# A change to a kernel

A Trainium2 kernel in raw Bass. Each change is traced through the code before it is run; then its result is given, and at the end why.

## The inputs

From the reference program:

~~~python
D_MODEL = 1024
BATCH = 1
SEQ = 256
DEPTH = 2
M_HEADS = 4
M_HEAD_DIM = 64
M_WIDTH = M_HEADS * M_HEAD_DIM
A_HEADS = 8
A_HEAD_DIM = 64
A_WIDTH = A_HEADS * A_HEAD_DIM
S_GROUPS = 16
S_GROUP_DIM = 16
S_WIDTH = S_GROUPS * S_GROUP_DIM
S_STATE = 64
D_MIX = M_WIDTH + A_WIDTH + S_WIDTH
CONV_K = 4
M_CHUNK = 64
MOBA_BLOCK = 256
MOBA_TOPK = 3
MOBA_QCHUNK = 32
ROPE_THETA = 500000.0
ROPE_DIM = A_HEAD_DIM // 4
N_GROUPS = 4
EXPERTS_PER_GROUP = 8
N_EXPERTS = N_GROUPS * EXPERTS_PER_GROUP
EXPERT_TOPK = 2
D_EXPERT = 512
DISPATCH_BLOCK = 128
EPS = 1e-6
COL_SIZES = [M_WIDTH, M_WIDTH, M_WIDTH, M_WIDTH, M_HEADS, M_HEADS,
             A_WIDTH, A_WIDTH, A_WIDTH,
             S_WIDTH]
D_IN = int(sum(COL_SIZES))
COL_SPLITS = [int(c) for c in np.cumsum(COL_SIZES)[:-1]]
kernel_name = "hymba_style_mlstm_moba_s5_hmoe"
F32 = jnp.float32
~~~

The reference program's inputs, by name, type and shape:

~~~text
x: float32 [1, 256, 1024]
norm1_g: float32 [2, 1024]
w_in: float32 [2, 1024, 2824]
m_bias_i: float32 [2, 4]
m_bias_f: float32 [2, 4]
m_conv_w: float32 [2, 4, 512]
m_conv_b: float32 [2, 512]
m_out_g: float32 [2, 4, 64]
a_q_g: float32 [2, 64]
a_k_g: float32 [2, 64]
a_out_g: float32 [2, 8, 64]
s_a_re: float32 [2, 16, 64]
s_a_im: float32 [2, 16, 64]
s_b_re: float32 [2, 16, 64, 16]
s_b_im: float32 [2, 16, 64, 16]
s_c_re: float32 [2, 16, 16, 64]
s_c_im: float32 [2, 16, 16, 64]
s_d: float32 [2, 16, 16]
s_log_dt: float32 [2, 16]
s_glu_w: float32 [2, 256, 256]
s_glu_b: float32 [2, 256]
s_out_g: float32 [2, 16, 16]
w_out: float32 [2, 1024, 1024]
norm2_g: float32 [2, 1024]
r_group_w: float32 [2, 1024, 4]
r_group_b: float32 [2, 4]
r_expert_w: float32 [2, 1024, 32]
r_expert_b: float32 [2, 32]
e_w_gate: float32 [2, 32, 1024, 512]
e_w_up: float32 [2, 32, 1024, 512]
e_w_down: float32 [2, 32, 512, 1024]
~~~

## The kernel

This version passes the check below. Parts that the changes do not touch are left out, as marked.

~~~python
import math
from contextlib import ExitStack
import numpy as np
import concourse.bass as bass
from concourse import mybir
L = 2
T = 256
D = 1024
P = 128
NT = T // P
KD = D // P
DIN = 2824
MH, AH, HD = 4, 8, 64
SG, SH, SS = 16, 16, 64
ST = SG * SS // P
NE, DE = 32, 512
KF = DE // P
UT = 32
PAIR = 2 * UT
# ... lines 20 to 23 left out
EPS = 1e-6
# ... lines 25 to 34 left out
C_IDENT = 0
# ... lines 36 to 46 left out
C_EPS = C_P + 1
C_MHALF = C_EPS + 1
NC = C_MHALF + 2
R_CW, R_CB, R_MG, R_AG, R_SG, R_SD, R_GB, R_LR, R_LI, R_DT = 0, 16, 20, 22, 26, 28, 30, 32, 40, 48
NR = 56
def constants():
# ... lines 53 to 68 left out
    c[:, C_GID:C_GID + NE] = np.arange(NE) // 8
    c[:, C_P] = p
    c[:, C_EPS] = EPS
    c[:, C_MHALF:C_MHALF + 2] = -0.5
    return c
def build(nc, out, consts, x, norm1_g, w_in, m_bias_i, m_bias_f, m_conv_w, m_conv_b, m_out_g, a_q_g, a_k_g, a_out_g,
          s_a_re, s_a_im, s_b_re, s_b_im, s_c_re, s_c_im, s_d, s_log_dt, s_glu_w, s_glu_b, s_out_g, w_out, norm2_g,
          r_group_w, r_group_b, r_expert_w, r_expert_b, e_w_gate, e_w_up, e_w_down):
    with ExitStack() as ctx:
        def sb(name, shape, dt=F32):
            return ctx.enter_context(nc.sbuf_tensor(name, shape, dt))
        def sem(name):
            return ctx.enter_context(nc.semaphore(name))
        ring = sb("ring", [P, NTILE, TILE])
        flat = ring[:, :, :].rearrange("p q n -> p (q n)")
        def over(tile, o, shape):
            n = math.prod(shape)
            names = " ".join(f"x{i}" for i in range(len(shape)))
            sizes = {f"x{i}": n for i, n in enumerate(shape)}
            return ring[:, tile, o:o + n].rearrange(f"p ({names}) -> p {names}", **sizes)
        cst = sb("cst", [P, NC])
        xres = sb("xres", [P, NT, D])
        xs = sb("xs", [P, NT, D])
        hT = sb("hT", [P, KD, T])
        mixT = sb("mixT", [P, KD, T])
        rows = mixT[0:R_DT, 4, 0:P]
# ... lines 95 to 100 stand in the diff
        bc = sb("bc", [P, 2, 2, P])
        bi = sb("bi", [MH, 2])
        qk = over(5, 0, (NT, 2, 512))
        qkT = over(5, 2048, (2, 4, T))
        av = sb("av", [P, NT, 512])
        scr = sb("scr", [P, 1024])
        conv = over(4, 0, (4, T + 3))
        qkm = over(4, 1040, (4, T))
        vm = sb("vm", [P, NT, T])
        so = sb("so", [P, NT, T])
        tab = over(3, 0, (2, ST, T))
        uT = sb("uT", [P, 2, T])
        bT = sb("bT", [P, 4, P])
        cT = sb("cT", [P, 4, P])
        gr = over(4, 2064, (6, T))[0:MH]
        small = sb("small", [P, 202])
# ... lines 117 to 129 stand in the diff
        probT = hT[:, 4:8, :].rearrange("p (b a) t -> p b (a t)", b=2)
        work = hT[:, :, :].rearrange("p k t -> p (k t)")
        xTe = work[:, 0:512].rearrange("p (k s) -> p k s", k=KD)
# ... lines 133 to 135 left out
        es = work[:, 1536:1792]
        hx = work[:, 1792:2048]
        hit = scr[:, 0:128].rearrange("p (j s) -> p j s", j=NT)
        hitw = scr[:, 128:384].rearrange("p (j h s) -> p j h s", j=NT, h=2)
        rows_g = mixT[:, 6:8, :].rearrange("p k t -> p (k t)")
        hit2 = scr[:, 384:640].rearrange("p (a j s) -> p a j s", a=2, j=NT)
        rt = so[:, :, :].rearrange("p j n -> p (j n)")
        rv = vm[:, :, :].rearrange("p j n -> p (j n)")
        PS = ctx.enter_context(nc.psum_tensor("PS", [P, 8, 512], F32))
        ident = cst[:, C_IDENT:C_IDENT + P]
        ones = cst[:, C_ONES:C_ONES + P]
# ... lines 147 to 162 stand in the diff
        s_dr = sem("log_steps_spread")
        s_pcp = sem("columns_turned")
        s_pc = sem("columns_ready")
# ... lines 166 to 214 left out
        s_pv = sem("a_values")
# ... lines 216 to 236 left out
        s_op = sem("out_product")
        s_rp = sem("router_logits")
        s_rg = sem("router_group")
        s_rge = sem("router_group_exp")
        s_rv = sem("router_top")
        s_rve = sem("router_top_exp")
# ... lines 243 to 249 stand in the diff
        s_gs0 = sem("first_rows_copied")
        s_rT0 = sem("first_rows_turned")
        s_xte0 = sem("first_xT_ready")
# ... lines 253 to 255 left out
        s_rT = sem("pair_rows_turned")
        s_xte = sem("pair_xT_ready")
# ... lines 258 to 270 left out
        def sc(o, n=ST):
            return small[:, o:o + n]
        ss, rs = sc(0, 2), sc(2, 2)
# ... lines 274 to 293 left out
        sh = rt[:, 142:146].rearrange("p (a j) -> p a j", a=2)
# ... lines 295 to 315 left out
        def wchunk(c):
            w = sum(n for _, n in CH[c])
            t = (6, 7, 8, 0, 1, 2)[c]
            return ring[:, t, 0:KD * w].rearrange("p (k n) -> p k n", k=KD)
        wout = flat[:, 6 * TILE:8 * TILE].rearrange("p (k n) -> p k n", k=KD)
        NLOAD = 3 * NE
# ... lines 322 to 328 left out
        def at(ap, l):
            return ap[bass.ds(l, 1)]
        block = ctx.enter_context(nc.Block())
        def wait_apart(eng, s, value):
            if isinstance(value, int):
                eng.wait_ge(s, value)
                return
            value = eng.to_reg(value)
            eng.wait_ge(s_cst, 16)
            eng.wait_ge(s, value)
        QK_BANK = (1, 2, 3, 1)
        def unit(u):
            if u < 2:
# ... lines 342 to 355 stand in the diff
            row(R_LI, at(s_a_im, l).rearrange("l (i a) s -> (l i) (a s)", a=2), ST)
            par(ldt[:, 0:2], at(s_log_dt, l).rearrange("l (i a) -> (l i) a", a=2))
            row(R_CW, at(m_conv_w, l).rearrange("l j (c p) -> (l j c) p", p=P), 16)
            row(R_CB, at(m_conv_b, l).rearrange("l (c p) -> (l c) p", p=P), 4)
            row(R_MG, at(m_out_g, l).rearrange("l (c h) d -> (l c) (h d)", h=2), 2)
            row(R_AG, at(a_out_g, l).rearrange("l (c h) d -> (l c) (h d)", h=2), 4)
# ... lines 362 to 380 stand in the diff
                t = n % NTILE
                sp.dma_start(ring[:, t, :], we_v[kind_of(n)][bass.ds(pairs_on * 2 + (l * NE + expert_of(n)), 1)][0]
                             ).then_inc(s_tile[t], 16)
            def load_chunk(c, l):
                a = 0
# ... lines 386 to 392 stand in the diff
                wait_apart(sp, s_pj, 12 * l + 4)
                sp.dma_start(wout, at(wo_v, l)[0]).then_inc(s_wo, 16)
                wait_apart(sp, s_pj, 12 * l + 6)
                load_matrix(l, 8)
                for n in range(3):
                    wait_apart(sp, s_pj, 12 * l + (8 + 2 * n))
                    load_matrix(l, n)
                wait_apart(sp, s_mixm, l + 1)
                load_matrix(l, 4)
                wait_apart(sp, s_xr, ST * l + ST)
                wait_apart(sp, s_xi, ST * l + ST)
                load_matrix(l, 3)
                wait_apart(sp, s_onT, 2 * l + 2)
                load_matrix(l, 5)
                wait_apart(sp, s_op, 2 * l + 2)
                load_matrix(l, 6)
# ... lines 409 to 415 stand in the diff
                    done = sp.value_load(ctl[0:1, bass.ds(i3 * 3 + (C_PASS + 1 + i), 1)], min_val=1, max_val=L * MAXN)
                    wait_apart(sp, s_used[kind_of(n - NTILE)], done)
                with sp.Fori(0, 4) as i3:
# ... lines 419 to 426 left out
                if not last:
                    for c in range(6):
                        if (NLOAD + c) % 2:
                            tile_free(NLOAD + c)
# ... lines 431 to 437 stand in the diff
            r = slice(4 * hf, 4 * hf + 4)
            tt = cst[:, C_T:C_T + T].unsqueeze(1).broadcast_to([P, 4, T])
            s, c = tab[:, 1, r, :], tab[:, 0, r, :]
            eng.tensor_tensor(s, tt, phih[:, r].unsqueeze(2).broadcast_to([P, 4, T]), ALU.mult)
            eng.drain()
            eng.tensor_scalar(c, s, ROUND, -ROUND, ALU.add, ALU.add)
            eng.drain()
            eng.tensor_tensor(s, s, c, ALU.subtract)
            eng.tensor_tensor(tmp, tt, phil[:, r].unsqueeze(2).broadcast_to([P, 4, T]), ALU.mult)
            eng.drain()
            eng.tensor_tensor(s, s, tmp, ALU.add)
            eng.drain()
            eng.tensor_scalar(c, s, ROUND, -ROUND, ALU.add, ALU.add)
            eng.drain()
            eng.tensor_tensor(s, s, c, ALU.subtract)
            eng.drain()
            eng.tensor_scalar(c, s, 0.25, None, ALU.add)
            eng.drain()
            eng.tensor_scalar(tmp, c, ROUND, -ROUND, ALU.add, ALU.add)
            eng.drain()
            return eng.tensor_tensor(c, c, tmp, ALU.subtract)
# ... lines 459 to 469 stand in the diff
                    b = i % 2
                    pool.wait_ge(s_bu, ST * l + (i + 1))
                    if i >= 2:
                        pool.wait_ge(s_xr, ST * l + (i - 1))
# ... lines 474 to 478 left out
                def turn_out(i):
                    b = i % 2
                    pool.wait_ge(s_zi, ST * l + (i + 1))
# ... lines 482 to 488 left out
                for i in range(ST):
                    if i + 1 == ST // 2:
                        pool.wait_ge(s_tab, 2 * l + 2)
# ... lines 492 to 527 stand in the diff
                act.activation(mag, t0, ACT.Exp).then_inc(s_mag, 1)
                act.wait_ge(s_pj, 12 * l + 1)
                act.copy(uT[:, :, :].rearrange("p a n -> p (a n)"), PS[:, 0, :]).then_inc(s_uT, 1)
                act.wait_ge(s_cvz, l + 1)
                for c in range(2):
                    act.wait_ge(s_pj, 12 * l + (3 + c))
                    act.copy(conv[:, 2 * c:2 * c + 2, 3:T + 3],
                             PS[:, 2 + c, :].rearrange("p (a t) -> p a t", a=2)).then_inc(s_cv, 1)
                act.wait_ge(s_cTp, l + 1)
                act.copy(cT[:, :, :].rearrange("p a n -> p (a n)"), PS[:, 5, :]).then_inc(s_cT, 1)
                act.wait_ge(s_gf, l + 1)
                act.activation(gr[:, 2, :], gr[:, 1, :], ACT.Exp)
                act.drain()
                act.activation(gr[:, 2, :], gr[:, 2, :], ACT.Ln, bias=1.0).then_inc(s_gl, 1)
                for j in range(NT):
                    act.wait_ge(s_pj, 12 * l + (5 + j))
                    act.copy(vm[:, j, :], PS[:, j, 0:256]).then_inc(s_vm, 1)
                    act.activation(so[:, j, :], PS[:, j, 256:512], ACT.Exp, scale=-1.0).then_inc(s_oe, 1)
                act.wait_ge(s_cy, l + 1)
                act.activation(scr[:, :], qkm[:, :, :].rearrange("p c t -> p (c t)"), ACT.Exp,
                               scale=-1.0).then_inc(s_ce, 1)
                for a in range(2):
                    for j in range(NT):
                        act.wait_ge(s_pj, 12 * l + (7 + 2 * a + j))
                        act.copy(qk[:, j, a, :], PS[:, 2 * (1 - a) + j, :]).then_inc(s_aq, 1)
                    if a == 0:
                        for hf, ready in enumerate((s_fracv, s_frac)):
                            r = slice(4 * hf, 4 * hf + 4)
# ... lines 556 to 561 stand in the diff
                    return act.activation(out_, out_, ACT.Exp, scale=-0.5)
                def copy_bu(i):
                    act.wait_ge(s_bup, ST * l + (i + 1))
                    if i >= 2:
                        act.wait_ge(s_y, ST * l + (i - 1))
                    act.copy(bu[:, i % 2, :, :].rearrange("p c t -> p (c t)"), PS[:, 6, :]).then_inc(s_bu, 1)
                act.wait_ge(s_gT, l + 1)
                act.activation(emt, aT[:, :, 1, :], ACT.Exp).then_inc(s_fl, 1)
                act.wait_ge(s_bTp, l + 1)
                act.copy(bT[:, :, :].rearrange("p a n -> p (a n)"), PS[:, 6, :]).then_inc(s_bT, 1)
                copy_bu(0)
                for h in range(MH):
# ... lines 574 to 576 left out
                    act.activation(dec[:, h % 2, 0:256], PS[:, 4, 0:256], ACT.Exp, bias=aT[:, 0, 0, h:h + 1])
                    act.activation(dec[:, h % 2, 256:384], PS[:, 4, 256:384], ACT.Exp,
                                   bias=aT[:, 1, 0, h:h + 1]).then_inc(s_de, 1)
                    if h == 0:
                        act.wait_ge(s_qn, l + 1)
                        rms(qss, qss, HD).then_inc(s_qr, 1)
                    copy_bu(1 + h)
                for j in range(NT):
                    act.wait_ge(s_pj, 12 * l + (11 + j))
                    act.copy(av[:, j, :], PS[:, 2 + j, :]).then_inc(s_av, 1)
                act.wait_ge(s_msq, l + 1)
                rms(mss, mss, HD).then_inc(s_mrs, 1)
                copy_bu(5)
                for u in range(6):
# ... lines 591 to 594 left out
                    for i, h in enumerate(hs):
                        last = act.activation(prob[:, u % 2, w * i:w * i + w], PS[:, u % 2, w * i:w * i + w], ACT.Exp,
                                              bias=amx[:, j, h:h + 1], scale=0.125,
                                              accum_out=ars[:, j, h:h + 1])
# ... lines 599 to 602 left out
                act.activation(scr[:, 512:1024], scr[:, 512:1024], ACT.Exp, scale=-1.5957691216057308).then_inc(s_gx, 1)
                for j in range(NT):
                    act.wait_ge(s_osq, 2 * l + (j + 1))
                    rms(oss[:, j, :], oss[:, j, :], HD).then_inc(s_ors, 1)
                act.wait_ge(s_glu, l + 1)
                for c in range(2):
                    last = act.activation(scr[:, 512 + T * c:512 + T * c + T], PS[:, 6, T * c:T * c + T], ACT.Exp,
                                          bias=ngb[:, c:c + 1], scale=-1.0)
                last.then_inc(s_glx, 1)
                act.wait_ge(s_ym, l + 1)
# ... lines 613 to 625 stand in the diff
                with act.Fori(0, total) as q:
                    one_pass(p0 + q)
        @block.vector
        def _(dve):
# ... lines 630 to 661 stand in the diff
                                        ALU.mult)
                V.drain()
                for h in range(2):
                    last = V.tensor_tensor(hitw[:, :, h, :], hit2[:, 0], hit2[:, 1], ALU.add)
                last.then_inc(s_hw, 1)
                V.tensor_scalar(sw, sw, -float(PAIR), None, ALU.add)
                hits(s_hit)
                dve.wait_ge(s_eg, n + 1)
                V.tensor_scalar(es, es, 1.0, None, ALU.add)
                V.drain()
                V.reciprocal(es, es)
                V.drain()
                V.tensor_tensor(es, es, PS[:, 1, 0:256], ALU.mult)
                V.drain()
                dve.wait_ge(s_ud, n + 1)
# ... lines 677 to 695 stand in the diff
                    for c in range(2):
                        last = V.scalar_tensor_tensor(cm[:, r, c], msk, sign,
                                                      cmat[:, r, c, :].unsqueeze(1).broadcast_to([P, 2, SS]),
# ... lines 699 to 701 left out
                lr, li = pc[:, R_LR:R_LR + ST], pc[:, R_LI:R_LI + ST]
# ... lines 703 to 717 left out
                V.tensor_scalar(gf, PS[0:MH, 1, 256:512], bi[:, 1:2], None, ALU.add)
                V.tensor_scalar(ga, PS[0:MH, 1, 0:256], bi[:, 0:1], None, ALU.add)
# ... lines 720 to 754 left out
                V.tensor_tensor(qf, qf, scr[:, :], ALU.mult).then_inc(s_qkm, 1)
# ... lines 756 to 763 left out
                def turn_in(i):
                    b = i % 2
                    dve.wait_ge(s_bu, ST * l + (i + 1))
                    if i >= 2:
                        dve.wait_ge(s_xi, ST * l + (i - 1))
# ... lines 769 to 775 left out
                def turn_out(i):
                    b = i % 2
                    dve.wait_ge(s_wi, ST * l + (i + 1))
# ... lines 779 to 913 left out
                def turned(u):
                    dve.wait_ge(s_pTp, 6 * l + (u + 1))
                    if u >= 2:
                        dve.wait_ge(s_pv, 6 * l + (u - 1))
                    V.tensor_copy(probT[:, u % 2, :], PS[:, 2 + u % 2, :]).then_inc(s_pT, 1)
                def heads(j):
                    dve.wait_ge(s_pv, 6 * l + (2 if j == 0 else 6))
# ... lines 921 to 931 left out
                    V.tensor_tensor(o, o, bcast(oss[:, j, :], HD), ALU.mult).then_inc(s_on, 1)
# ... lines 933 to 950 left out
                dve.wait_ge(s_y, ST * l + ST)
                dve.wait_ge(s_xi, ST * l + ST)
# ... lines 953 to 972 left out
                for c in range(2):
                    dve.wait_ge(s_onT, 2 * l + (c + 1))
                    for i in range(2):
                        last = V.tensor_scalar(mixT[:, 2 + 2 * c + i, :], PS[:, 2 + c, T * i:T * i + T],
# ... lines 977 to 987 left out
                for c in range(2):
                    last = V.scalar_tensor_tensor(mixT[:, 6 + c, :], y_[:, T * c:T * c + T],
                                                  pc[:, R_SG + c:R_SG + c + 1], e_[:, T * c:T * c + T], ALU.mult, ALU.mult)
                last.then_inc(s_mixs, 1)
# ... lines 992 to 1000 stand in the diff
                V.memset(gl8, -3.0e38)
                V.drain()
# ... lines 1003 to 1009 left out
                V.tensor_tensor(pex, lg[:, :, 0:4], gmx[:, :, 0:1].broadcast_to([P, NT, 4]), ALU.subtract).then_inc(s_rg, 1)
# ... lines 1011 to 1013 left out
                gid = cst[:, C_GID:C_GID + NE].unsqueeze(1).broadcast_to([P, NT, NE])
                V.tensor_tensor(elp, gid, gsel.broadcast_to([P, NT, NE]), ALU.not_equal)
# ... lines 1016 to 1058 left out
                V.tensor_tensor_scan(pend, cst[:, C_ONES:C_ONES + NPAIR], npass, 0.0, ALU.mult, ALU.add)
# ... lines 1060 to 1063 left out
                V.tensor_scalar(pst[:, :, 1], pst[:, :, 0], float(PAIR), float(UT), ALU.mult, ALU.add)
                V.tensor_scalar(pst[:, :, 0], pst[:, :, 0], float(PAIR), None, ALU.mult)
                V.drain()
                V.tensor_tensor(rnk, rnk, rv[:, 160:192].unsqueeze(1).broadcast_to([P, NT, NE]), ALU.add)
# ... lines 1068 to 1071 left out
                V.tensor_reduce(sh.rearrange("p a j -> p (a j)"), rtm.rearrange("p a j n -> p (a j) n"), X, ALU.add)
# ... lines 1073 to 1075 left out
                V.tensor_copy(sw, sh)
# ... lines 1077 to 1081 left out
                V.drain()
                V.tensor_copy(past[:, 0:1], upr[:, NPAIR - 1:NPAIR])
                V.tensor_copy(ctl[:, C_PASS + 1:C_PASS + 1 + NPAIR], upr).then_inc(s_ctl, 1)
# ... lines 1085 to 1115 stand in the diff
                for k in range(KD):
                    for h in range(2):
                        r = slice(64 * h, 64 * h + 64)
                        last = pe.matmul(PS[r, 0, PAIR * k:PAIR * k + PAIR], rows_g[r, k::KD], ident[r, r], start=True,
                                         stop=True)
                last.then_inc(ready, 1)
# ... lines 1122 to 1128 left out
            def one_pass(l, n, i, i3):
                def weights(kind):
                    for u in range(2):
                        t, count = arrivals(l, 6 * i + 2 * kind + u)
                        wait_apart(pe, s_tile[t], i3 * 32 + count)
                        yield ring[:, t, :]
                def in_product(kind, bank):
                    w = [t.rearrange("p (k n c) -> p k n c", k=KD, c=KF) for t in weights(kind)]
                    for k in range(KD):
                        for h in range(2):
                            for u in range(2):
                                o = 64 * h + UT * u
                                last = pe.matmul(PS[o:o + UT, bank, 0:256], xTe[:, k, UT * u:UT * u + UT],
                                                 w[u][:, k, :, 2 * h:2 * h + 2], start=k == 0, stop=k == KD - 1)
                    last.then_inc(s_used[kind], 1)
                pe.wait_ge(s_xte, n + 1)
                in_product(0, 1)
                combine(n, False)
                in_product(1, 2)
                pe.wait_ge(s_hit, n + 1)
                gather(s_gath)
                pe.wait_ge(s_h, n + 1)
                for c in range(2):
                    last = pe.transpose(PS[:, 2, T + P * c:T + P * c + P], hx[:, c::2], ident)
                last.then_inc(s_hps, 1)
                pe.wait_ge(s_hw, n + 1)
                for j in range(NT):
                    last = pe.transpose(PS[:, 1, T + P * j:T + P * j + P],
                                        hitw[:, j, :, :].rearrange("p h s -> p (h s)"), ident)
                last.then_inc(s_wt, 1)
                wait_apart(pe, s_gs, n + 1)
                turn_gathered(s_rT)
                w = [t.rearrange("p (k n) -> p k n", k=KF) for t in weights(2)]
                pe.wait_ge(s_hte, n + 1)
                for c in range(KF):
                    for h in range(2):
                        for u in range(2):
                            o = 64 * h + UT * u
                            hc = 64 * (c // 2) + UT * u
                            last = pe.matmul(PS[o:o + UT, 3, :], hTe[:, c % 2, hc:hc + UT],
                                             w[u][:, c, 512 * h:512 * h + 512], start=c == 0, stop=c == KF - 1)
                last.then_inc(s_dd, 1)
                pe.wait_ge(s_wpt, n + 1)
            pe.sem_inc(s_ys, 1)
            pe.sem_inc(s_xte, 1)
# ... lines 1174 to 1183 stand in the diff
                                         hT[:, k, :], start=k == 0, stop=k == KD - 1)
                    if job:
                        last.then_inc(s_pj, 1)
                def by_token(j, bank, c):
                    for k in range(KD):
                        last = pe.matmul(PS[:, bank, :], hT[:, k, P * j:P * j + P], wchunk(c)[:, k, 0:512],
                                         start=k == 0, stop=k == KD - 1)
                    last.then_inc(s_pj, 1)
                pe.wait_ge(s_win[0], 32 * l + 32)
                by_feature(0, 0, 0, 0, 0, P)
# ... lines 1194 to 1199 stand in the diff
                pe.wait_ge(s_cm, l + 1)
                for i in range(4):
                    last = pe.transpose(PS[:, 5, P * i:P * i + P], scr[:, P * i:P * i + P], ident)
# ... lines 1203 to 1213 left out
                for j in range(NT):
                    for w, r in enumerate((4, 3)):
                        o = 8 * j + 4 * w
                        last = pe.transpose(PS[:, 4, o:o + MH], gr[:, r, P * j:P * j + P], ident[0:MH, 0:MH])
# ... lines 1218 to 1222 left out
                mqk = cst[:, C_MQK:C_MQK + P]
# ... lines 1224 to 1244 left out
                def bu_product(i):
# ... lines 1246 to 1248 left out
                    else:
                        pe.wait_ge(s_bu, ST * l + i)
# ... lines 1251 to 1265 left out
                def y_product(i):
                    m = 32 * (i % 4)
                    pe.wait_ge(s_xr, ST * l + (i + 1))
                    pe.wait_ge(s_xi, ST * l + (i + 1))
# ... lines 1270 to 1336 left out
                def values(u):
                    j, w, hs = unit(u)
                    pe.wait_ge(s_pT, 6 * l + (u + 1))
                    for i, h in enumerate(hs):
                        for k in range(w // P):
                            last = pe.matmul(PS[:, 4 + j, HD * h:HD * h + HD], probT[:, u % 2, w * i + P * k:w * i + P * k + P],
                                             av[:, k, HD * h:HD * h + HD], start=k == 0, stop=k == w // P - 1)
                    last.then_inc(s_pv, 1)
# ... lines 1345 to 1362 left out
                scores(5)
                y_product(7)
                turn_probs(4)
# ... lines 1366 to 1371 stand in the diff
                        last = pe.matmul(PS[:, 6, T * co:T * co + T], gluw[:, ci, P * co:P * co + P],
                                         scr[:, T * ci:T * ci + T], start=ci == 0, stop=ci == 1)
                last.then_inc(s_glu, 1)
                pe.wait_ge(s_on, 2 * l + 2)
                for c in range(2):
                    for i in range(2):
                        for j in range(NT):
                            o = T * i + P * j
                            last = pe.transpose(PS[:, 2 + c, o:o + P], qk[:, j, 0, P * (2 * c + i):P * (2 * c + i) + P],
                                                ident)
                    last.then_inc(s_onT, 1)
                def out_part(j, ks):
                    for n2 in range(2):
                        for k in ks:
                            last = pe.matmul(PS[:, 2 * j + n2, :], mixT[:, k, P * j:P * j + P],
                                             wout[:, k, 512 * n2:512 * n2 + 512], start=k == 0, stop=k == KD - 1)
# ... lines 1388 to 1392 left out
                for c in range(2):
                    last = pe.matmul(PS[:, 7, T * c:T * c + T], cst[:, C_BLK:C_BLK + P], scr[:, 512 + T * c:512 + T * c + T],
# ... lines 1395 to 1398 left out
                for j in range(NT):
                    out_part(j, range(6, KD)).then_inc(s_op, 1)
                zero = cst[32:64, C_SEL:C_SEL + P]
# ... lines 1402 to 1407 stand in the diff
                                         start=k == 0, stop=k == KD - 1)
                last.then_inc(s_rp, 1)
                pe.wait_ge(s_mk, l + 1)
                bef = cst[:, C_BEFORE:C_BEFORE + P]
                pe.matmul(PS[:, 1, 0:NE], bef, mks[:, 0, :], start=True, stop=True)
                pe.matmul(PS[:, 1, NE:2 * NE], ones, mks[:, 0, :], start=True, stop=False)
                pe.matmul(PS[:, 1, NE:2 * NE], bef, mks[:, 1, :], start=False, stop=True)
                pe.matmul(PS[:, 1, 2 * NE:3 * NE], ones, mks[:, 0, :], start=True, stop=False)
                pe.matmul(PS[:, 1, 2 * NE:3 * NE], ones, mks[:, 1, :], start=False, stop=True).then_inc(s_rk, 1)
                pe.wait_ge(s_hit0, l + 1)
                gather(s_gath0)
                pe.wait_ge(s_gs0, l + 1)
                turn_gathered(s_rT0)
                wait_apart(pe, s_ctl, l + 1)
                pe.wait_ge(s_xte0, l + 1)
                def expert_pair(i, i3):
                    passes = pe.value_load(ctl[0:1, bass.ds(i3 * 3 + (C_NP + i), 1)], min_val=1, max_val=MAXN // 2)
                    past_n = pe.value_load(ctl[0:1, bass.ds(i3 * 3 + (C_PASS + i), 1)], min_val=0, max_val=L * MAXN)
                    with pe.Fori(0, passes) as q:
                        one_pass(l, past_n + q, i, i3)
# ... lines 1428 to 1431 left out
                n = pe.value_load(ctl[0:1, C_PASS + NPAIR:C_PASS + NPAIR + 1], min_val=1, max_val=L * MAXN)
# ... lines 1433 to 1451 left out
~~~

## The check

Each version is built for the chip and then run in the instruction-level simulator with its race detector on. The run must end, and the outputs must be finite and agree with the reference within bounds. A version can fail by a data race, a semaphore race, a deadlock, NaN or inf, wrong values, a read of memory that it has not written, or a refusal by the build. The simulator fills memory that was never written with NaN and refuses most reads of bytes that still belong to an earlier tile.

## Change 1, to the kernel above

~~~diff
--- before.py
+++ after.py
@@ -95,6 +95,7 @@
         ldt = mixT[0:ST, 5, 0:2 + P]
         pc = sb("pc", [P, NR])
         qkg = sb("qkg", [P, 2, HD])
+        gT = sb("gT", [P, L, 2, KD])
         rw = sb("rw", [P, KD, 36])
         rb = sb("rb", [P, 36])
         gluw = sb("gluw", [P, 2, T])
@@ -117,13 +118,13 @@
         ctl = sb("ctl", [1, 2 + 2 * NPAIR], I32)
         past = sb("past", [1, 2])
         idx = sb("idx", [P, 2, NT, 8], U32)
-        gains = (mixT[:, 0:4, :].rearrange("p c t -> p (c t)"), av[:, :, :].rearrange("p a n -> p (a n)"))
         bmat = bc[:, 0, :, :].rearrange("p r (i h) -> p r i h", h=SH)
         cmat = bc[:, 1, :, :].rearrange("p r (c s) -> p r c s", s=SS)
         pm = mixT[:, 2:4, :].rearrange("p c n -> p (c n)")[:, 0:384]
         dec = conv[:, :, :].rearrange("p c n -> p (c n)")[:, 0:768].rearrange("p (b n) -> p b n", b=2)
         rnd = mixT[:, 0:4, :]
         bu = xs[:, 0, :].rearrange("p (b c t) -> p b c t", b=2, c=2)
+        diag = xs[:, 0, 0:NT * P].rearrange("p (j n) -> p j n", j=NT)
         zz = xs[:, 1, :].rearrange("p (b c t) -> p b c t", b=2, c=2)
         ptmp = mixT[:, 6:8, :]
         prob = hT[:, 0:4, :].rearrange("p (b a) t -> p b (a t)", b=2)
@@ -147,16 +148,16 @@
         eps = cst[:, C_EPS:C_EPS + 1]
         s_cst = sem("constants_in")
         s_x = sem("x_in")
-        s_gain = [sem(f"gain_in_{i + 1}") for i in range(2)]
-        s_par = sem("small_weights_in")
-        NPAR = 23
+        s_gain = sem("gains_in")
+        s_par = [sem(f"{k}_in") for k in ("rows", "s5_and_head_weights", "router_weights")]
+        NPAR = (10, 9, 4)
         s_win = [sem(f"w_in_{c}") for c in range(6)]
         s_wo = sem("w_out_in")
         s_tile = [sem(f"expert_tile_in_{t}") for t in range(NTILE)]
         s_pj = sem("projected")
         s_ss = sem("square_sums")
-        s_rs = sem("row_scales")
-        s_xs = sem("xs_ready")
+        s_xad = sem("residual_added")
+        s_dg = sem("row_scales_diagonal")
         s_xT = sem("xs_turned")
         s_hTv = sem("hT_by_vector")
         s_hTa = sem("hT_by_scalar")
@@ -243,7 +244,6 @@
         s_mk = sem("masks_ready")
         s_rk = sem("ranks_ready")
         s_ctl = sem("units_ready")
-        s_xf = sem("x_final")
         s_out = sem("stored")
         s_hit0 = sem("first_hits_ready")
         s_gath0 = sem("first_gathered")
@@ -342,14 +342,11 @@
                 return 0, P, range(u, AH, 2)
             h0 = (0, 4, 1, 5)[u - 2]
             return 1, T, range(h0, h0 + 3, 2)
-        def load_gain(eng, l):
-            eng.dma_start(gains[0], at(norm1_g, l)[0:1, :].broadcast_to([P, D])).then_inc(s_gain[0], 16)
         def load_small(eng, l):
-            n = 0
-            def par(dst, src):
-                nonlocal n
-                n += 1
-                eng.dma_start(dst, src).then_inc(s_par, 16)
+            n = [0, 0, 0]
+            def par(dst, src, g=0):
+                n[g] += 1
+                eng.dma_start(dst, src).then_inc(s_par[g], 16)
             def row(r, src, k):
                 par(rows[r:r + k, :], src)
             row(R_LR, at(s_a_re, l).rearrange("l (i a) s -> (l i) (a s)", a=2), ST)
@@ -362,19 +359,21 @@
             row(R_SG, at(s_out_g, l).rearrange("l (c h) d -> (l c) (h d)", h=8), 2)
             row(R_SD, at(s_d, l).rearrange("l (c h) d -> (l c) (h d)", h=8), 2)
             row(R_GB, at(s_glu_b, l).rearrange("l (c p) -> (l c) p", p=P), 2)
+            par(bi[:, 0:1], at(m_bias_i, l).rearrange("l h -> h l"), 1)
+            par(bi[:, 1:2], at(m_bias_f, l).rearrange("l h -> h l"), 1)
             for r, (b, c) in enumerate(((s_b_re, s_c_re), (s_b_im, s_c_im))):
-                par(bmat[:, r], at(b, l).rearrange("l (i a) s h -> (l a s) i h", a=2))
-                par(cmat[:, r], at(c, l).rearrange("l (c g) h s -> (l g h) c s", c=2))
-            par(gluw[:, :, :], at(s_glu_w, l).rearrange("l (c p) n -> (l p) c n", p=P))
-            par(bi[:, 0:1], at(m_bias_i, l).rearrange("l h -> h l"))
-            par(bi[:, 1:2], at(m_bias_f, l).rearrange("l h -> h l"))
-            par(qkg[:, 0, :], at(a_q_g, l).broadcast_to([P, HD]))
-            par(qkg[:, 1, :], at(a_k_g, l).broadcast_to([P, HD]))
-            par(rw[:, :, 0:4], at(r_group_w, l).rearrange("l (p k) n -> (l p) k n", k=KD))
-            par(rw[:, :, 4:36], at(r_expert_w, l).rearrange("l (p k) n -> (l p) k n", k=KD))
-            par(rb[:, 0:4], at(r_group_b, l).broadcast_to([P, 4]))
-            par(rb[:, 4:36], at(r_expert_b, l).broadcast_to([P, NE]))
-            assert n == NPAR, n
+                par(cmat[:, r], at(c, l).rearrange("l (c g) h s -> (l g h) c s", c=2), 1)
+                par(bmat[:, r], at(b, l).rearrange("l (i a) s h -> (l a s) i h", a=2), 1)
+            par(qkg[:, 0, :], at(a_q_g, l).broadcast_to([P, HD]), 1)
+            par(qkg[:, 1, :], at(a_k_g, l).broadcast_to([P, HD]), 1)
+            par(gluw[:, :, :], at(s_glu_w, l).rearrange("l (c p) n -> (l p) c n", p=P), 1)
+            par(rw[:, :, 0:4], at(r_group_w, l).rearrange("l (p k) n -> (l p) k n", k=KD), 2)
+            par(rw[:, :, 4:36], at(r_expert_w, l).rearrange("l (p k) n -> (l p) k n", k=KD), 2)
+            par(rb[:, 0:4], at(r_group_b, l).broadcast_to([P, 4]), 2)
+            par(rb[:, 4:36], at(r_expert_b, l).broadcast_to([P, NE]), 2)
+            assert tuple(n) == NPAR, n
+        def parameters(eng, g, l):
+            eng.wait_ge(s_par[g], 16 * NPAR[g] * (l + 1))
         @block.sync
         def _(sp):
             def load_matrix(l, n, pairs_on=0):
@@ -386,7 +385,6 @@
                 for c0, n in CH[c]:
                     sp.dma_start(wchunk(c)[:, :, a:a + n], at(win_v, l)[0, :, :, c0:c0 + n]).then_inc(s_win[c], 16)
                     a += n
-            load_gain(sp, 0)
             for c in range(6):
                 load_chunk(c, 0)
             def layer(l, last):
@@ -409,7 +407,6 @@
                 load_matrix(l, 7)
                 wait_apart(sp, s_ctl, l + 1)
                 if not last:
-                    load_gain(sp, l + 1)
                     load_small(sp, l + 1)
                 def tile_free(n, i3=0):
                     i = (n - NTILE) // 6
@@ -431,7 +428,7 @@
                         load_chunk(c, l + 1)
             for l in range(L):
                 layer(l, l == L - 1)
-            sp.wait_ge(s_xf, L)
+            sp.wait_ge(s_xad, 2 * NT * L)
             sp.dma_start(out_v, xres[:, :, :]).then_inc(s_out, 16)
             sp.wait_ge(s_out, 16)
         def phases(eng, hf, tmp):
@@ -459,11 +456,7 @@
         @block.gpsimd
         def _(pool):
             pool.wait_ge(s_cst, 16)
-            def rsqrt_rows(n):
-                pool.wait_ge(s_ss, n + 1)
-                pool.tensor_tensor(rs, ss, cst[:, C_MHALF:C_MHALF + 2], ALU.pow).then_inc(s_rs, 1)
             for l in range(L):
-                rsqrt_rows(2 * l)
                 pool.wait_ge(s_phi, l + 1)
                 phases(pool, 1, rnd).then_inc(s_frac, 1)
                 def turn_in(i):
@@ -492,36 +485,53 @@
                     if i + 1 < ST:
                         turn_in(i + 1)
                     turn_out(i)
-                wait_apart(pool, s_pv, 6 * l + 6)
-                pool.dma_start(gains[1], at(norm2_g, l)[0:1, :].broadcast_to([P, D])).then_inc(s_gain[1], 16)
-                rsqrt_rows(2 * l + 1)
         @block.scalar
         def _(act):
             def rows_gathered(gath, gs, n):
                 act.wait_ge(gath, n + 1)
                 act.copy(rows_g, PS[:, 0, :]).then_inc(gs, 1)
-            def rows_turned(gT, xte, n):
-                act.wait_ge(gT, n + 1)
-                act.copy(xTe.rearrange("p k s -> p (k s)"), PS[:, 0, :]).then_inc(xte, 1)
             def one_pass(n):
                 act.wait_ge(s_gd, n + 1)
                 act.activation(es, PS[:, 1, 0:256], ACT.Exp, scale=-1.0).then_inc(s_eg, 1)
                 rows_gathered(s_gath, s_gs, n)
                 act.wait_ge(s_hps, n + 1)
                 act.copy(hTe.rearrange("p c s -> p (c s)"), PS[:, 2, 256:512]).then_inc(s_hte, 1)
-                rows_turned(s_rT, s_xte, n)
                 act.wait_ge(s_dd, n + 1)
                 act.copy(Y, PS[:, 3, :]).then_inc(s_ys, 1)
-            def half_turned(n, j):
+            def normed(l, gi):
+                n = 2 * l + gi
+                if n == 0:
+                    act.wait_ge(s_x, 16)
+                else:
+                    act.wait_ge(s_xad, NT * n - NT + 1)
+                act.activation(scr[:, :], xres[:, 0, :], ACT.Square, accum_out=ss[:, 0:1])
+                for j in range(NT):
+                    if j:
+                        act.wait_ge(s_ss, n + 1)
+                    else:
+                        act.drain()
+                    act.activation(rs[:, j:j + 1], ss[:, j:j + 1], ACT.Ln, bias=eps, scale=1.0 / D)
+                    act.drain()
+                    act.activation(rs[:, j:j + 1], rs[:, j:j + 1], ACT.Exp, scale=-0.5)
+                    act.drain()
+                    act.activation(diag[:, j, :], ident, ACT.Copy, scale=rs[:, j:j + 1]).then_inc(s_dg, 1)
+                act.wait_ge(s_gain, 32 * L)
                 for b in (1, 3):
-                    act.wait_ge(s_xT, 8 * n + 4 * j + b + 1)
-                    act.copy(hT[:, 2 * b:2 * b + 2, :].rearrange("p k t -> p (k t)"), PS[:, b, :]).then_inc(s_hTa, 1)
+                    act.wait_ge(s_xT, 4 * n + b + 1)
+                    for k in (2 * b, 2 * b + 1):
+                        last = act.activation(hT[:, k, :], PS[:, b, T * (k % 2):T * (k % 2) + T], ACT.Copy,
+                                              scale=gT[:, l, gi, k:k + 1])
+                    last.then_inc(s_hTa, 1)
             act.dma_start(cst[:, :], consts).then_inc(s_cst, 16)
             act.dma_start(xres[:, :, :], x_v).then_inc(s_x, 16)
+            for l in range(L):
+                for gi, g in enumerate((norm1_g, norm2_g)):
+                    act.dma_start(gT[:, l, gi, :], at(g, l).rearrange("l (p k) -> (l p) k", k=KD)).then_inc(s_gain, 16)
             load_small(act, 0)
+            act.preload_act_table_set("natural_log_exp_and_others")
             act.wait_ge(s_cst, 16)
             for l in range(L):
-                half_turned(l, 0)
+                normed(l, 0)
                 act.wait_ge(s_pc, l + 1)
                 act.activation(dtc, pc[:, R_DT:R_DT + ST], ACT.Exp).then_inc(s_dt, 1)
                 act.wait_ge(s_lr, l + 1)
@@ -556,6 +566,7 @@
                             act.wait_ge(ready, l + 1)
                             act.activation(tab[:, 0, r, :], tab[:, 0, r, :], ACT.Sin, scale=TURN)
                             act.activation(tab[:, 1, r, :], tab[:, 1, r, :], ACT.Sin, scale=TURN).then_inc(s_tab, 1)
+                        act.preload_act_table_set("natural_log_exp_and_others")
                 def rms(out_, in_, w):
                     act.activation(out_, in_, ACT.Ln, bias=eps, scale=1.0 / w)
                     act.drain()
@@ -613,13 +624,12 @@
                 act.activation(scr[:, 512:1024], PS[:, 7, :], ACT.Ln, bias=eps)
                 act.drain()
                 act.activation(scr[:, 512:1024], scr[:, 512:1024], ACT.Exp, scale=-0.5).then_inc(s_yr, 1)
-                half_turned(l, 1)
+                normed(l, 1)
                 act.wait_ge(s_rg, l + 1)
                 act.activation(pex, pex, ACT.Exp).then_inc(s_rge, 1)
                 act.wait_ge(s_rv, l + 1)
                 act.activation(dif, dif, ACT.Exp).then_inc(s_rve, 1)
                 rows_gathered(s_gath0, s_gs0, l)
-                rows_turned(s_rT0, s_xte0, l)
                 wait_apart(act, s_ctl, l + 1)
                 total = act.value_load(c_tot, min_val=NPAIR, max_val=MAXN - 1)
                 p0 = act.value_load(c_p0, min_val=0, max_val=(L - 1) * (MAXN - 1))
@@ -630,32 +640,31 @@
             V = nc.vector
             V.memset(past[:, :], 0.0)
             V.drain()
-            def norm_rows(n, l, gi):
-                for j in range(NT):
-                    V.tensor_tensor_reduce(xs[:, j, :], xres[:, j, :], xres[:, j, :], 1.0, 0.0, ALU.mult, ALU.add,
-                                           ss[:, j:j + 1])
-                V.drain()
-                V.tensor_scalar(ss, ss, 1.0 / D, EPS, ALU.mult, ALU.add).then_inc(s_ss, 1)
-                dve.wait_ge(s_rs, 2 * l + (gi + 1))
-                dve.wait_ge(s_gain[gi], 16 * l + 16)
-                for j in range(NT):
-                    last = V.scalar_tensor_tensor(xs[:, j, :], xres[:, j, :], rs[:, j:j + 1], gains[gi], ALU.mult, ALU.mult)
-                last.then_inc(s_xs, 1)
+            def bcast(ap, n):
+                return ap.unsqueeze(len(ap.shape)).broadcast_to(list(ap.shape) + [n])
+            def norm_rows(l, gi):
+                n = 2 * l + gi
+                V.tensor_tensor_reduce(xs[:, 1, :], xres[:, 1, :], xres[:, 1, :], 1.0, 0.0, ALU.mult, ALU.add,
+                                       ss[:, 1:2]).then_inc(s_ss, 1)
+                dve.wait_ge(s_gain, 32 * L)
                 for b in (0, 2):
-                    dve.wait_ge(s_xT, 8 * l + (4 * gi + b + 1))
-                    V.tensor_copy(hT[:, 2 * b:2 * b + 2, :].rearrange("p k t -> p (k t)"), PS[:, b, :]).then_inc(s_hTv, 1)
+                    dve.wait_ge(s_xT, 4 * n + b + 1)
+                    V.tensor_tensor(hT[:, 2 * b:2 * b + 2, :], PS[:, b, :].rearrange("p (k t) -> p k t", k=2),
+                                    bcast(gT[:, l, gi, 2 * b:2 * b + 2], T), ALU.mult).then_inc(s_hTv, 1)
+            def rows_turned(l, turned, xte, n):
+                dve.wait_ge(turned, n + 1)
+                V.tensor_tensor(xTe, PS[:, 0, :].rearrange("p (k s) -> p k s", k=KD), bcast(gT[:, l, 1, :], PAIR),
+                                ALU.mult).then_inc(xte, 1)
             iota = cst[:, C_T:C_T + PAIR]
             def hits(ready):
                 for j in range(NT):
-                    V.tensor_scalar(hit[:, j, :], iota, sh[:, 0, j:j + 1], None, ALU.is_equal)
-                V.drain()
-                for j in range(NT):
-                    last = V.scalar_tensor_tensor(hit[:, j, :], iota, sh[:, 1, j:j + 1], hit[:, j, :], ALU.is_equal,
-                                                  ALU.add)
-                last.then_inc(ready, 1)
-                V.drain()
+                    for a in range(2):
+                        V.tensor_scalar(hit2[:, a, j, :], iota, sh[:, a, j:j + 1], rs[:, j:j + 1], ALU.is_equal, ALU.mult)
+                V.drain()
+                V.tensor_tensor(hit, hit2[:, 0], hit2[:, 1], ALU.add).then_inc(ready, 1)
                 V.tensor_scalar(sh, sh, -float(PAIR), None, ALU.add)
-            def one_pass(n):
+                V.drain()
+            def one_pass(l, n):
                 for j in range(NT):
                     for a in range(2):
                         V.tensor_scalar(hit2[:, a, j, :], iota, sw[:, a, j:j + 1], wgt[:, j, a:a + 1], ALU.is_equal,
@@ -677,19 +686,19 @@
                 V.tensor_tensor(hx, es, PS[:, 2, 0:256], ALU.mult).then_inc(s_h, 1)
                 dve.wait_ge(s_wt, n + 1)
                 V.tensor_copy(hitT.rearrange("p j t -> p (j t)"), PS[:, 1, 256:512]).then_inc(s_wpt, 1)
-            def bcast(ap, n):
-                return ap.unsqueeze(len(ap.shape)).broadcast_to(list(ap.shape) + [n])
+                rows_turned(l, s_rT, s_xte, n)
             dve.wait_ge(s_cst, 16)
             dve.wait_ge(s_x, 16)
             for l in range(L):
                 V.memset(conv[:, :, 0:3], 0.0).then_inc(s_cvz, 1)
-                norm_rows(2 * l, l, 0)
-                dve.wait_ge(s_par, l * (16 * NPAR) + 16 * NPAR)
+                norm_rows(l, 0)
+                parameters(dve, 0, l)
                 V.tensor_copy(ldt[:, 2:2 + P].rearrange("i (a s) -> i a s", a=2),
                               ldt[:, 0:2].unsqueeze(2).broadcast_to([ST, 2, SS])).then_inc(s_dr, 1)
                 dve.wait_ge(s_pcp, l + 1)
                 V.tensor_copy(pc[:, :], PS[:, 4, 0:NR]).then_inc(s_pc, 1)
                 V.drain()
+                parameters(dve, 1, l)
                 cm = scr[:, 0:512].rearrange("p (r c a s) -> p r c a s", r=2, c=2, a=2)
                 msk = cst[:, C_CMASK:C_CMASK + P].rearrange("p (a s) -> p a s", a=2)
                 for r, sign in enumerate((1.0, -1.0)):
@@ -992,9 +1001,10 @@
                 for j in range(NT):
                     dve.wait_ge(s_op, 2 * l + (j + 1))
                     V.tensor_tensor(xres[:, j, :], xres[:, j, :],
-                                    PS[:, 2 * j:2 * j + 2, :].rearrange("p b n -> p (b n)"), ALU.add)
-                V.drain()
-                norm_rows(2 * l + 1, l, 1)
+                                    PS[:, 2 * j:2 * j + 2, :].rearrange("p b n -> p (b n)"), ALU.add).then_inc(s_xad, 1)
+                V.drain()
+                norm_rows(l, 1)
+                parameters(dve, 2, l)
                 dve.wait_ge(s_rp, l + 1)
                 V.tensor_tensor(lg, PS[:, 0, 0:128].rearrange("p (j n) -> p j n", j=NT)[:, :, 0:36],
                                 rb[:, :].unsqueeze(1).broadcast_to([P, NT, 36]), ALU.add)
@@ -1085,31 +1095,33 @@
                 wait_apart(dve, s_ctl, l + 1)
                 total = dve.value_load(c_tot, min_val=NPAIR, max_val=MAXN - 1)
                 p0 = dve.value_load(c_p0, min_val=0, max_val=(L - 1) * (MAXN - 1))
-                dve.wait_ge(s_gath0, l + 1)
+                rows_turned(l, s_rT0, s_xte0, l)
                 with dve.Fori(0, total) as q:
-                    one_pass(p0 + q)
+                    one_pass(l, p0 + q)
                 dve.wait_ge(s_moe, l + 1)
                 for j in range(NT):
-                    last = V.tensor_tensor(xres[:, j, :], xres[:, j, :],
-                                           PS[:, 4 + 2 * j:6 + 2 * j, :].rearrange("p b n -> p (b n)"), ALU.add)
-                last.then_inc(s_xf, 1)
+                    V.tensor_tensor(xres[:, j, :], xres[:, j, :],
+                                    PS[:, 4 + 2 * j:6 + 2 * j, :].rearrange("p b n -> p (b n)"), ALU.add).then_inc(s_xad, 1)
                 V.drain()
         @block.tensor
         def _(pe):
             def turn_xs(l, gi):
-                pe.wait_ge(s_xs, 2 * l + (gi + 1))
-                for k in range(KD):
-                    for j in range(NT):
+                n = 2 * l + gi
+                if n == 0:
+                    pe.wait_ge(s_x, 16)
+                for j in range(NT):
+                    pe.wait_ge(s_dg, NT * n + j + 1)
+                    for k in range(KD):
                         o = (k % 2) * T + j * P
-                        last = pe.transpose(PS[:, k // 2, o:o + P], xs[:, j, k::KD], ident)
-                    if k % 2:
-                        last.then_inc(s_xT, 1)
-                pe.wait_ge(s_hTv, 4 * l + (2 * gi + 2))
-                pe.wait_ge(s_hTa, 4 * l + (2 * gi + 2))
+                        last = pe.matmul(PS[:, k // 2, o:o + P], xres[:, j, k::KD], diag[:, j, :], start=True, stop=True)
+                        if j == NT - 1 and k % 2:
+                            last.then_inc(s_xT, 1)
+                pe.wait_ge(s_hTv, 2 * n + 2)
+                pe.wait_ge(s_hTa, 2 * n + 2)
             def gather(ready):
                 for j in range(NT):
                     for h in range(2):
-                        last = pe.matmul(PS[64 * h:64 * h + 64, 0, :], hit[:, j, :], xs[:, j, 512 * h:512 * h + 512],
+                        last = pe.matmul(PS[64 * h:64 * h + 64, 0, :], hit[:, j, :], xres[:, j, 512 * h:512 * h + 512],
                                          start=j == 0, stop=j == NT - 1)
                 last.then_inc(ready, 1)
             def turn_gathered(ready):
@@ -1174,10 +1186,6 @@
             pe.wait_ge(s_cst, 16)
             for l in range(L):
                 turn_xs(l, 0)
-                wait_apart(pe, s_par, l * (16 * NPAR) + 16 * NPAR)
-                pe.transpose(PS[:, 4, 0:R_DT], rows[:, :], ident[0:R_DT, 0:R_DT])
-                wait_apart(pe, s_dr, l + 1)
-                pe.transpose(PS[:, 4, R_DT:NR], ldt[:, 2:2 + P], ident[0:ST, 0:ST]).then_inc(s_pcp, 1)
                 def by_feature(job, bank, half, c, col, m, o=0):
                     for k in range(KD):
                         last = pe.matmul(PS[o:o + m, bank, T * half:T * half + T], wchunk(c)[:, k, col:col + m],
@@ -1194,6 +1202,10 @@
                 by_feature(1, 0, 1, 0, P, P)
                 by_feature(0, 1, 0, 0, 256, MH)
                 by_feature(1, 1, 1, 0, 260, MH)
+                parameters(pe, 0, l)
+                pe.transpose(PS[:, 4, 0:R_DT], rows[:, :], ident[0:R_DT, 0:R_DT])
+                pe.wait_ge(s_dr, l + 1)
+                pe.transpose(PS[:, 4, R_DT:NR], ldt[:, 2:2 + P], ident[0:ST, 0:ST]).then_inc(s_pcp, 1)
                 pe.wait_ge(s_win[1], 16 * l + 16)
                 for c in range(4):
                     by_feature(c % 2, 2 + c // 2, c % 2, 1, P * c, P)
@@ -1366,6 +1378,7 @@
                 values(4)
                 turn_probs(5)
                 values(5)
+                parameters(pe, 1, l)
                 pe.wait_ge(s_z, l + 1)
                 for co in range(2):
                     for ci in range(2):
@@ -1402,6 +1415,7 @@
                 for b in range(4, 8):
                     pe.matmul(PS[:, b, :], zero, cst[32:64, C_T:C_T + 512], start=True, stop=False)
                 turn_xs(l, 1)
+                parameters(pe, 2, l)
                 for j in range(NT):
                     for k in range(KD):
                         last = pe.matmul(PS[:, 0, 64 * j:64 * j + 36], hT[:, k, P * j:P * j + P], rw[:, k, :],
~~~

### Trace

1. Hunks in order.
 - Adds `gT` [P, L, 2, KD]; drops the `gains` aliases; puts `diag` on `xs[:, 0, 0:256]`, the bytes of `bu`.
 - Semaphores: one `s_gain`, three `s_par` with counts (10, 9, 4), new `s_xad` and `s_dg`; `s_rs`, `s_xs`, `s_xf` go.
 - `load_small` is regrouped; sync waits `s_xad` at the end; gpsimd loses its row-scale work and gain load.
 - Scalar gets `normed`, the gain loads and two table preloads, and loses `rows_turned`.
 - Vector: `norm_rows` handles row tile 1 only, the hT copies multiply by `gT`, `hits` scales by `rs`, and `rows_turned` moves here; both residual adds increment `s_xad` per j.
 - Tensor: `turn_xs` becomes matmuls by `diag`, j outermost, banks 0-3; `gather` reads `xres`; the parameter transposes into bank 4 move later.

2. Do the DMA counts meet their waits? Group 0 has nine `row` loads and one `ldt` load: 10. Group 1 has 2 biases, 4 matrices, 2 head gains, 1 `gluw`: 9. Group 2 has 4. The waits of 160, 144 and 64 per layer therefore need every load. `s_gain` gets L * 2 = 4 loads, 64 in all, and every wait is for `32 * L` = 64. The Trainium skill's DMA page says that only the full count means that all data landed, and these waits are for full counts.

3. Is the arithmetic of the new norm right? `pe.matmul(PS[:, k // 2, o:o + P], xres[:, j, k::KD], diag[:, j, :])` gives out[m, t] = xres[t, m*8+k] * rs[t]. `gT` is loaded by "l (p k) -> (l p) k", so partition m, column k holds gain m*8+k. The product with `gT` is the normalised, transposed row. `rs` is Exp(-0.5 * Ln(ss/D + eps)), with `s_cst` awaited before the loop. Each matmul has start and stop true and accumulates nothing, so clearing a bank's bits loses no value. `hits` puts `rs` into the selection matrix, and vector's `rows_turned` applies `gT[:, l, 1]`, which restores scale and gain for the experts. The values agree.

4. Does `s_xad` count correctly? Each layer gives two increments after the out product and two after the experts, four in all. `normed` waits `NT * n - NT + 1`: n = 1 gives 1, n = 2 gives 3, n = 3 gives 5. Each is the first add of the right pair. The end wait is 2*2*2 = 8, the total. In each case only the j = 0 add is covered.

5. Is `xres[:, 1]` read too early? Scalar reads only `xres[:, 0, :]`. For j = 1 it waits `s_ss`, which vector gives after both adds and the tile 1 reduction. PE's j = 1 matmuls wait `s_dg` of 2n + 2, hence that `s_ss`. The row data are ordered.

6. Does `diag` collide with `bu`? Before n = 1, gpsimd's and vector's uses of `bu` precede vector's adds, since vector has waited `s_xi` at ST*l + ST. The later `copy_bu` runs on scalar after `normed` has waited `s_xT` at 4n + 4, the last read of `diag`. Nothing overlaps.

7. Are scalar's writes to `scr` safe? At n = 1 the earlier uses of `scr` feed mixT, then the out product, then the first add, which is awaited. At n = 2 the hit matrices have been consumed: vector's `rows_turned` waits `s_rT`, later than `gather`, before the final adds. This holds.

8. Which PSUM banks does `turn_xs(l, 1)` overwrite, and who is still reading them? The vector add before it is
 `dve.wait_ge(s_op, 2 * l + (j + 1))` and then `PS[:, 2 * j:2 * j + 2, :]`.
 So j = 0 reads banks 0 and 1, and j = 1 reads banks 2 and 3. In the passing code PE began `turn_xs` with a wait on `s_xs`, which came after both adds. That wait is removed.
 New code, l = 0, n = 1: PE runs `out_part(0)`, `out_part(1)` and the zero matmuls to banks 4-7, then waits `pe.wait_ge(s_dg, NT * n + j + 1)`, that is 3. Two increments remain from n = 0, so the third is scalar's diagonal for j = 0.
 Scalar gives it after `act.wait_ge(s_xad, 1)`, Square of `xres[:, 0]`, Ln, Exp and the Copy. The `if j:` branch keeps the `s_ss` wait for j = 1 only.
 After `s_dg` = 3, PE loops k = 0..7 for j = 0, into banks 0, 0, 1, 1, 2, 2, 3, 3. The matmuls with k = 4..7 write columns 0:128 and 256:384 of banks 2 and 3.

9. Could another edge hold those matmuls until the second add is done? `s_op` = 2 goes from PE to vector, the wrong direction. `s_xad` = 1 covers banks 0 and 1 only. The `s_hTv` and `s_hTa` waits come after the loop. Scalar's earlier `s_ym` wait precedes the out product's end. Neither the zero matmuls nor anything printed between them and k = 4 waits on vector. Vector's second add is thus unordered with PE's writes to banks 2 and 3. The Trainium skill's PSUM page says that a PE write against a VectorE access of one bank and quadrant is a collision, not arbitrated by the hardware. If PE came first, the add would also take normalised values as out product. The other case, n = 2, is harmless: the expert adds read banks 4-7 while `turn_xs` writes banks 0-3.

10. Do the remaining places stop the run sooner? The parameter transposes wait group 0 and `s_dr`, which needs `s_xT` and loads already issued, so no cycle forms. `rows_turned` on vector precedes the next pass, as PE's `s_xte` wait expects. `diag` and `gT` are SBUF operands written before use, and per-partition scale pointers are a ScalarE feature. In layer 0's first norm no vector read of banks 0-3 is pending, so nothing breaks before the second norm.

11. The forecast rests on the second norm of layer 0. PE's j = 0 matmuls into banks 2 and 3 have no order against vector's j = 1 residual add reading those banks. Scalar's Square and small operations may give the add time to finish, but that is timing, not order, and a race detector should report it. Wrong values would be only a schedule-dependent result of the same fault. The likely first failure is a PSUM data race.

Verdict before the run: it fails with a data race (chance of passing: 7 in 100).

### Result

The version failed with a data race.

~~~text
PsumBankConflict: PSUM bank conflict (core 0): DVE READ(PS) and the earlier PE WRITE(PS) both use PSUM bank 2, partitions 0-31, and nothing orders them: the earlier instruction is PE instruction #393 and engine DVE is only synchronized with PE instructions through #384.
Prior Instruction I-3260 :  PE Matmult out=[dt.float32@PS_set+1024:[[4096, 128], [1, 128]]] in=[dt.float32@xs_set:[[2048, 128], [1, 128]], dt.float32@xres_set+4:[[2048, 128], [8, 128]]] start_tensor_calc=True stop_tensor_calc=True tile_size=(128, 128) tile_position=(0, 0) 
Current Instruction I-1963 : DVE TensorTensor wait:S[out_product]>=2 out=[dt.float32@xres_set+1024:[[2048, 128], [1, 1024]]] in=[dt.float32@xres_set+1024:[[2048, 128], [1, 1024]], dt.float32@PS_set+1024:[[4096, 128], [1, 1024]]] op=AluOpType.add  update:S[residual_added]++1
~~~

## Trying a fix

Steps 8 and 9 found this fault. Vector's j = 1 add (wait `out_product` >= 2) reads PSUM bank 2; PE instruction #393 is a `diag` matmul with `xres` at offset 4, and vector knows PE only through #384. `turn_xs` needs a wait covering both residual adds.

~~~diff
--- before.py
+++ after.py
@@ -1110,4 +1110,6 @@
                 if n == 0:
                     pe.wait_ge(s_x, 16)
+                else:
+                    pe.wait_ge(s_xad, NT * n)
                 for j in range(NT):
                     pe.wait_ge(s_dg, NT * n + j + 1)
~~~

`s_xad` reaches 2, 4 and 6 after both adds for n = 1, 2 and 3, all by vector in order, so PE enters banks 2 and 3 only after their last reader. The adds need only earlier PE work, so no cycle forms; the final count stays 8. For n = 2 the wait is merely stricter. A fault that the first one hid in the expert passes, such as the reuse of `hit2`, remains the main risk. Chance of passing: 84 in 100.

The patched version failed with a data race.

~~~text
RaceCondition: Single-core race (core 0)
WRITE(scr) without proper synchronization with prior op READ(scr) which is DVE instruction #325, but this WRITE is only synchronized with DVE instructions through #323.
Prior Instruction I-2094 : DVE TensorTensor out=[dt.float32@scr_set+192:[[1024, 128], [128, 2], [1, 64]]] in=[dt.float32@scr_set+384:[[1024, 128], [1, 128]], dt.float32@scr_set+512:[[1024, 128], [1, 128]]] op=AluOpType.add  update:S[pair_weighted_hits]++1
[cut]
~~~

### A second try, on top of the first

The PSUM bank conflict no longer shows; the check now reports an overlap that the first one hid. The prior instruction, DVE #325, adds columns from `scr` 384 and 512 into offset 192 and increments `pair_weighted_hits`: it is the h = 1 `hitw` add in `one_pass`, reading `hit2`. The message is cut before the current instruction. By the code it is likely the `V.tensor_scalar(hit2[:, a, j, :], ...)` in `hits(s_hit)`, since only the decrement of `sw` lies between. Synchronization through #323 fits the drain before the two `hitw` adds. Change 1 made `hits` use `hit2` as scratch; formerly it wrote `hit`. A drain between those adds and `hits` is needed. The calls' other end is already covered: `hits` drains after reading `hit2`.

~~~diff
--- before.py
+++ after.py
@@ -675,4 +675,5 @@
                 last.then_inc(s_hw, 1)
                 V.tensor_scalar(sw, sw, -float(PAIR), None, ALU.add)
+                V.drain()
                 hits(s_hit)
                 dve.wait_ge(s_eg, n + 1)
~~~

The drain makes both `hitw` reads of `hit2` finish before `hits` rewrites it, and also covers the update of `sw`. It waits on no other engine and changes no semaphore count, so it adds no deadlock and no space. The next pass is ordered by the drain that ends `hits`. What weighs against passing is a further fault in the expert passes or in layer 1, which neither run may have reached. Chance of passing: 83 in 100.

The patched version passed the check.

The passing run bears out both repairs together; the patched version was not run on a chip. The drain cures the reuse of `hit2`: the reads of both `hitw` adds finish before `hits` writes there. The run does not show that a chip would have gone wrong without it. Placed before the whole `j` loop, the `s_xad` wait also holds the matmuls into banks 0 and 1 until the second add is done, which gives up that overlap.

## Why change 1 failed

The deciding rule is in the first message, and the Trainium skill's PSUM page agrees: a PE write and a VectorE access of one bank and quadrant at once collide, unarbitrated. Before the change, `turn_xs` waited on `s_xs`, which came after both adds. A chip could be harmed too: colliding reads return wrong data, and an early PE write replaces the out product.

The second rule is the race detector's: a VectorE instruction that rewrites bytes which an earlier VectorE compute instruction reads, and which it does not read itself, needs an order such as a drain. Before the change `hits` wrote `hit`, not the inputs of the `hitw` adds.

The trace in hindsight. The forecast named the first failure rightly. Step 8 decided it, and step 9 tested for another edge and found none. The result settles the open doubt of step 11: the checker did report the pair, with the PE write as the earlier instruction. Bank 3 was likely exposed in the same way; the message does not name it.

Steps 6 and 7 lean partly on left-out `turn_in`, `scr` and mixT lines, and step 9's remark on `s_ym` on a left-out increment. Step 9 names n = 2 as the other case and leaves out n = 3, the second norm of layer 1, where the same wait covers only the j = 0 add.

The trace missed a second fault, which showed once the first was gone. Step 3 checked the values that `hits` forms, but no step followed `hit2`, which `hits` in `one_pass` rewrites with no drain after the `hitw` adds. The patched version passes with an order for each.

To carry over. When one wait that covered several tiles is replaced by per-tile signals, check which PSUM banks the first released step writes, across all its inner iterations, against the banks that the later tiles' reads still use. When a helper gets a new scratch buffer, check what at each of its calls still reads that buffer.
